# A change to a kernel

A Trainium2 kernel in raw Bass. Each change is traced through the code before it is run; then its result is given, and at the end why.

## The inputs

From the reference program:

~~~python
D_MODEL = 1024
BATCH = 1
SEQ = 256
DEPTH = 1
RET_HEADS = 4
RET_DK = 64
RET_DV = 128
RET_CHUNK = 128
RET_THETA = 10000.0
MOBA_HEADS = 8
MOBA_DH = 64
MOBA_BLOCK = 256
MOBA_TOPK = 3
MOBA_Q_CHUNK = 16
ROPE_THETA = 500000.0
ROPE_DIM = MOBA_DH // 4
RET_QK_W = RET_HEADS * RET_DK
RET_V_W = RET_HEADS * RET_DV
MOBA_W = MOBA_HEADS * MOBA_DH
D_MIX = RET_V_W + MOBA_W
D_IN = 2 * RET_QK_W + 2 * RET_V_W + 3 * MOBA_W
SPLITS = [int(v) for v in np.cumsum([RET_QK_W, RET_QK_W, RET_V_W, RET_V_W, MOBA_W, MOBA_W])]
N_EXPERTS = 32
TOP_K = 4
D_EXPERT = D_MODEL
SWIGLU_LIMIT = 7.0
SWIGLU_ALPHA = 1.702
MOE_BLOCK = 256
RMS_EPS = 1e-5
GN_EPS = 1e-6
NEG_INF = -1e30
kernel_name = "hybrid_retention_moba_moe_layer"
_drawn_inputs = setup_inputs
def setup_inputs(seed: int = 0) -> dict:
    key = jax.random.key(seed)
    ks = jax.random.split(key, 13)
    f32 = jnp.float32
    nrm = lambda k, shape, scale: jax.random.normal(k, shape, f32) * scale
    return {
        "x": nrm(ks[0], (BATCH, SEQ, D_MODEL), 1.0),
        "norm1_w": 1.0 + nrm(ks[1], (DEPTH, D_MODEL), 0.02),
        "w_in": nrm(ks[2], (DEPTH, D_MODEL, D_IN), D_MODEL ** -0.5),
        "ret_norm_w": 1.0 + nrm(ks[3], (DEPTH, RET_V_W), 0.02),
        "w_out": nrm(ks[4], (DEPTH, D_MIX, D_MODEL), D_MIX ** -0.5),
        "norm2_w": 1.0 + nrm(ks[5], (DEPTH, D_MODEL), 0.02),
        "w_router": nrm(ks[6], (DEPTH, D_MODEL, N_EXPERTS), D_MODEL ** -0.5),
        "b_router": nrm(ks[7], (DEPTH, N_EXPERTS), 0.01),
        "w1": nrm(ks[8], (DEPTH, N_EXPERTS, D_MODEL, 2 * D_EXPERT), D_MODEL ** -0.5),
        "b1": nrm(ks[9], (DEPTH, N_EXPERTS, 2 * D_EXPERT), 0.01),
        "w2": nrm(ks[10], (DEPTH, N_EXPERTS, D_EXPERT, D_MODEL), D_EXPERT ** -0.5),
        "b2": nrm(ks[11], (DEPTH, N_EXPERTS, D_MODEL), 0.01),
        "final_norm_w": 1.0 + nrm(ks[12], (D_MODEL,), 0.02),
    }
def setup_inputs(seed=0):
    import zlib
    import numpy as np
    out = dict(_drawn_inputs(seed))
    spreads = {}
    factors = {'b1': 8.0, 'b2': 8.0, 'final_norm_w': 2.884}
    for name, (base, spread) in spreads.items():
        noise = np.random.default_rng([zlib.crc32(name.encode()), seed]).standard_normal(out[name].shape)
        drawn = base * np.exp(spread * noise) if base else spread * noise
        out[name] = jnp.asarray(drawn.astype(out[name].dtype))
    for name, factor in factors.items():
        out[name] = (out[name] * factor).astype(out[name].dtype)
    return out
~~~

## The kernel

This version passes the check below. Parts that the changes do not touch are left out, as marked.

~~~python
import concourse.bass as bass
from concourse import mybir
from contextlib import ExitStack
F32 = mybir.dt.float32
BF16 = mybir.dt.bfloat16
I32 = mybir.dt.int32
ALU = mybir.AluOpType
ACT = mybir.ActivationFunctionType
AX = mybir.AxisListType
P = 128
SEQ = 256
T = SEQ // P
D = 1024
C = D // P
RET_HEADS, RET_DK, RET_DV = 4, 64, 128
MOBA_HEADS, MOBA_DH, MOBA_ROPE = 8, 64, 16
D_IN = 3072
E = 32
TOPK = 4
F = 1024
SLOTS = 64
ROUNDS = SEQ // SLOTS
BANK = 512
# ... lines 24 to 28 left out
WIN_COLS = SLOT_COLS // C
# ... lines 30 to 32 left out
W1_CHUNKS = C // 2
W2_CHUNKS = C // 4
STEP_CHUNKS = W1_CHUNKS + W2_CHUNKS
# ... lines 36 to 38 left out
ITERS = (E - PEEL - 2) // UNROLL
TURNS = UNROLL * STEP_CHUNKS // PAIRS
LAST = E - 1
BIAS_STEP, RESID_STEP, READ_STEP = 14, 20, 22
LAST_PARTS = [(0, 2), (2, 3), (3, 4)]
# ... lines 44 to 51 stand in the diff
WARM_X, WARM_WIN = 26, 12
DGE_SCRATCH = 1024
RQ, RK, RV, RG, MQ, MK, MV = 0, 256, 512, 1024, 1536, 2048, 2560
AREA_A, AREA_B, AREA_C, NAT_COLS = 0, 512, 1024, 1536
NAT_COL = [AREA_A, AREA_A + 256, AREA_B, AREA_B + 256, AREA_A, AREA_A + 256, AREA_B, AREA_B + 256,
           AREA_C, AREA_C + 256, AREA_B, AREA_B + 256]
NAT_V, NAT_RV, NAT_RG, NAT_RET, NAT_SIG = AREA_A, AREA_C, AREA_B, AREA_C, AREA_A
CHUNK_COL = [MQ, MK, MQ + 256, MK + 256, MV, MV + 256, RQ, RK, RV, RV + 256, RG, RG + 256]
FIRST_ORDER = [0, 1, 2, 3, 4, 5, 10, 9, 11, 8, 6, 7]
EARLY, EARLY_COLS = 9, 3 * 1024
WOUT_ORDER = [2, 3, 0, 1]
PLAIN = 2
COL_PAIRS = (WIN_CHUNKS - PLAIN) // 2
KH = C // 2
# ... lines 66 to 90 left out
def half_cols(half):
    return slice(half * BANK, (half + 1) * BANK)
# ... lines 93 to 104 left out
def turned_half(w, half):
    return w.rearrange("p (i h s) -> p h i s", h=2, s=4)[:, half, :, :]
def cut_count(g, n):
    return sum(len(cuts) for at, cuts in CUTS.items() if at < g) + n + 1
# ... lines 109 to 115 left out
def layer_kernel(nc, x, norm1_w, w_in, ret_norm_w, w_out, norm2_w, w_router, b_router,
# ... lines 117 to 124 left out
    with ctx:
        def sb(name, shape, dt=F32):
            return ctx.enter_context(nc.sbuf_tensor(name, shape, dt))
        def sem(name):
            return ctx.enter_context(nc.semaphore(name))
        ctx.enter_context(nc.allow_non_contiguous_dma(reason="norm weights, one element per partition and tile"))
        PS = ctx.enter_context(nc.psum_tensor("PS", [P, 8 * BANK], F32))
        def bank(b, n=1):
            return PS[:, b * BANK:(b + n) * BANK]
        ring = sb("ring", [P, SLOTS_1M, SLOT_COLS])
        cst = sb("cst", [P, KEPT_COLS])
        resid = sb("resid", [P, T, D])
        work = sb("work", [P, 12 * SEQ + 5 * SEQ])
# ... lines 138 to 148 left out
        n2w = sb("n2w", [P, C])
# ... lines 150 to 153 left out
        member = sb("member", [P, T, E], BF16)
        before_w = sb("before_w", [P, P], BF16)
        ones_w = sb("ones_w", [P, P], BF16)
        place = sb("place", [P, T, E])
        most = sb("most", [P, 1])
        most_i = sb("most_i", [1, 1], I32)
        c_at, at = {}, 0
# ... lines 161 to 163 left out
        at = 0
# ... lines 165 to 167 left out
        at = 0
# ... lines 169 to 171 left out
        ident, before, causal = (c_at[n] for n in ("ident", "before", "causal"))
        wr = c_at["wr"].rearrange("p (c e) -> p c e", c=C)
# ... lines 174 to 179 left out
        resid_v = resid[:, :, :].rearrange("p t (q i s) -> p t q s i", q=C // DEAL, s=DEAL)
        def x_cols(t, c):
            return resid_v[:, t, c // DEAL, c % DEAL, :]
        decay = c_at["decay"].rearrange("p (h n) -> p h n", h=RET_HEADS)
        slot_id = c_at["slot"]
        row_id = c_at["row"]
# ... lines 186 to 189 left out
        qkT = work[:, 0:12 * SEQ].rearrange("p (i n) -> p i n", n=SEQ)
        prob = work[:, 3072:3840].rearrange("p (s n) -> p s n", s=2)
        n1_rows = work[0:C, 3072:3200]
        probT = ring[:, HEAD_CHUNKS + 6, 768:1536].rearrange("p (s n) -> p s n", s=2)
        decayed = prob
# ... lines 195 to 201 stand in the diff
        dump_end = work[:, 0:D]
        fnw = ring[:, 2 * (ROUND_CHUNKS % PAIRS), 0:D]
        gh = work[:, 0:512].rearrange("p (c s) -> p c s", c=C)
        pick = work[:, 512:640].rearrange("p (t s) -> p t s", t=T)
        gx1 = work[:, 640:1152]
# ... lines 207 to 213 stand in the diff
        aT = work[:, 2816:3328].rearrange("p (c n) -> p c n", c=4)
        aT_last = s_sb.rearrange("p (c n) -> p c n", c=4)
        put_last = a_sb[:, 0:256]
        y_last = g_sb
        gx = g_sb
        moved_w = work[:, 1280:3328]
# ... lines 220 to 223 left out
        gatesT = scr[2 * E:3 * E, 0:SEQ]
# ... lines 225 to 231 left out
        chunk_used = sem("chunk_used")
# ... lines 233 to 249 left out
        late_in = sem("late_in")
# ... lines 251 to 300 left out
        h2T1a_ready = sem("h2T1a_ready")
        h2T1b_ready = sem("h2T1b_ready")
        wout_half_done = sem("wout_half_done")
        lT_done = sem("lT_done")
        lT_ready = sem("lT_ready")
        logits_done = sem("logits_done")
        top_ready = sem("top_ready")
        topexp_ready = sem("topexp_ready")
        member_ready = sem("member_ready")
# ... lines 310 to 314 left out
        dve_step = sem("dve_step")
        pick_ready = sem("pick_ready")
        pickg_ready = sem("pickg_ready")
        put_done = sem("put_done")
# ... lines 319 to 324 stand in the diff
        gather_done = sem("gather_done")
        bsel_ready = sem("bsel_ready")
        bias_done = sem("bias_done")
        gh0_ready = sem("gh0_ready")
        gh_ready = sem("gh_ready")
# ... lines 330 to 367 left out
        def t_part(p, i):
            cols = KH * WIN_COLS
# ... lines 370 to 385 left out
        def _(sp):
            def load_win(j, c0, c1, done):
                dst = ring[:, j, :].rearrange("p (c n) -> p c n", c=C)
                cols = slice(CHUNK_COL[j], CHUNK_COL[j] + WIN_COLS)
                sp.dma_start(dst[:, c0:c1, :], win_v[:, c0:c1, cols]).then_inc(done, 16)
            for half in range(2):
                sp.dma_start(resid[:, 0, half_cols(half)], x_v[:, 0, half_cols(half)]).then_inc(x_in[half], 16)
            load_win(0, 0, C // 2, win0_in)
            sp.dma_start(resid[:, 1, :], x_v[:, 1, :]).then_inc(x_in[2], 16)
# ... lines 395 to 406 left out
            sp.wait_ge(chunk_used, PLAIN)
# ... lines 408 to 410 left out
            for q in range(C // DEAL):
                sp.dma_start(n2w[:, DEAL * q:DEAL * (q + 1)], norm2_w[0, DEAL * q * P:DEAL * (q + 1) * P]
                             .rearrange("(p s) -> p s", s=DEAL)).then_inc(small_in, 16)
            sp.dma_start(retw, ret_norm_w.broadcast_to([P, 512])).then_inc(retw_in, 16)
            sp.dma_start(brb, b_router.broadcast_to([P, E])).then_inc(small_in, 16)
            sp.dma_start(wr.rearrange("p (q s) n -> p q (s n)", s=DEAL),
                         w_router.rearrange("l (q p s) n -> p (l q) (s n)", p=P, s=DEAL)).then_inc(small_in, 16)
# ... lines 418 to 482 left out
            def load_cut(j, k, freed):
# ... lines 484 to 486 left out
                at = 0
                for n, cut in enumerate(CUTS[freed]):
                    sp.wait_ge(early_used, cut_count(freed, n))
                    sp.dma_start(dst[:, at:cut], src[:, at:cut]).then_inc(early_in[freed], 16)
                    at = cut
# ... lines 492 to 530 left out
        def _(act):
# ... lines 532 to 559 left out
            def snap_sz(p):
                act.wait_ge(product_done, products(p, P5))
                nc.scalar.activation(nat_part(1, first_chunk(p)), bank(XYZ[p][2])[:, 0:WIN_COLS],
                                     ACT.Copy).then_inc(snap_ready, 1)
            def snap_su(p):
                act.wait_ge(product_done, products(p, P7))
                nc.scalar.activation(nat_part(1, first_chunk(p) + 1), bank(XYZ[p][0])[:, 0:WIN_COLS],
                                     ACT.Copy).then_inc(snap_ready, 1)
            def take_c21(p):
                act.wait_ge(c22_ready, p + 1)
                act.wait_ge(chunk_used, PLAIN + 2 * p + 2)
                nc.scalar.activation(nat_part(1, first_chunk(p)), bank(XYZ[p][0])[:, 0:WIN_COLS],
                                     ACT.Copy).then_inc(c21_ready, 1)
            def take_qkT(j):
                i = ROPE_ORDER.index(j)
                act.wait_ge(qkT_done, i + 1)
                nc.scalar.activation(qkT[:, QKT_TILE[j]:QKT_TILE[j] + 2, :],
                                     bank(6).rearrange("p (i n) -> p i n", i=2), ACT.Copy).then_inc(qkT_ready, 1)
            def exps(h):
                act.wait_ge(negmax_ready, h + 1)
                for t, (a, b) in enumerate(((0, P), (P, 3 * P))):
                    nc.scalar.activation(prob[:, h % 2, a:b], prob[:, h % 2, a:b], ACT.Exp,
                                         bias=stat[:, 8 + 2 * (h % 2) + t:9 + 2 * (h % 2) + t],
# ... lines 583 to 585 left out
            def take_probT(h):
# ... lines 587 to 589 left out
                nc.scalar.activation(probT[:, h % 2, :], bank(2 if h % 2 == 0 else 6)[:, 0:3 * P],
                                     ACT.Copy).then_inc(probT_ready, 1)
            def take_pv(g):
                act.wait_ge(pv_done, g + 1)
                nc.scalar.activation(mixT_moba[:, g, :], bank(3)[:, 0:SEQ], ACT.Copy).then_inc(pv_taken, 1)
# ... lines 595 to 658 left out
            def square_x2(t, half, ready):
                act.wait_ge(x2_ready, ready)
                act.wait_ge(sumsq_ready, T + 2 * t + half)
                at = 36 + 2 * t + half
                nc.scalar.activation(dump, resid[:, t, half_cols(half)], ACT.Square, scale=1.0 / 32.0,
                                     accum_out=stat[:, at:at + 1]).then_inc(sumsq_ready, 1)
# ... lines 665 to 670 left out
            for b in range(2):
                act.wait_ge(h2T_done, b + 1)
                nc.scalar.activation(h2T[:, 0, 4 * b:4 * b + 4, :], bank(b).rearrange("p (c n) -> p c n", c=4),
                                     ACT.Copy).then_inc(h2T0_ready, 1)
            square_x2(1, 0, 2)
            act.wait_ge(h2T_done, 3)
            nc.scalar.activation(h2T[:, 1, 0:4, :], bank(6).rearrange("p (c n) -> p c n", c=4),
# ... lines 678 to 683 stand in the diff
                                     bias=stat[:, 20 + t:21 + t]).then_inc(topexp_ready, 1)
            def take_rows(n):
                act.wait_ge(sig_ready, n)
                act.wait_ge(glin_ready, n)
                act.wait_ge(rows_done, n)
                nc.scalar.activation(gx, bank(4), ACT.Copy).then_inc(rows_ready, 1)
            act.wait_ge(rows_done, 1)
            nc.scalar.activation(gx1, bank(4), ACT.Copy).then_inc(rows_ready, 1)
            def expert_act(r, i, j):
# ... lines 693 to 699 left out
                if j == LAST:
                    act.wait_ge(actT_done, n + 1)
                    nc.scalar.activation(aT_last, bank(4).rearrange("p (c n) -> p c n", c=4), ACT.Copy
                                         ).then_inc(actT_ready, 1)
                    act.wait_ge(chunk_used, down_done(j, n))
                    nc.scalar.activation(y_sb, bank(5), ACT.Copy).then_inc(y_ready, 1)
                    return
                if j == E:
                    nc.scalar.activation(stat[:, 61:62], stat[:, 62:63], ACT.Sqrt)
                    act.wait_ge(chunk_used, down_done(j, n))
                    nc.scalar.activation(y_last, bank(1), ACT.Copy).then_inc(y_ready, 1)
                    return
                if j > 0:
                    act.wait_ge(chunk_used, down_done(j, n))
                    nc.scalar.activation(y_sb, bank(5), ACT.Copy).then_inc(y_ready, 1)
# ... lines 715 to 724 left out
            for t in range(T):
# ... lines 726 to 732 left out
                nc.scalar.activation(stat[:, 4 + t:5 + t], stat[:, 32 + t:33 + t], ACT.Sqrt,
                                     bias=stat[:, 60:61]).then_inc(std_ready, 1)
# ... lines 735 to 738 left out
            act.dma_start(out_v[:, 1, half_cols(0)], resid[:, 1, half_cols(0)]).then_inc(out_done, 16)
        @block.vector
        def _(dve):
            steps = [0]
            def link(ins):
                steps[0] += 1
                ins.then_inc(dve_step, 1)
                dve.wait_ge(dve_step, steps[0])
# ... lines 747 to 755 left out
            for b in range(4):
                t, c0 = b // 2, 4 * (b % 2)
                dve.wait_ge(xT_done, b + 1)
                nc.vector.tensor_tensor(hT[:, t, c0:c0 + 4, :], bank(b).rearrange("p (c n) -> p c n", c=4),
                                        w_cols(n1w, c0), ALU.mult).then_inc(hT_ready, 1)
            dve.wait_ge(sumsq_ready, T)
            nc.vector.tensor_scalar(stat[:, 2:4], stat[:, 0:2], RMS_EPS, None, ALU.add).then_inc(var_ready, 1)
# ... lines 763 to 771 left out
            for t in range(T):
                nc.vector.tensor_tensor(hn[:, t, :, :], hT[:, t, :, :],
                                        bank(7)[:, t * P:(t + 1) * P].unsqueeze(1).broadcast_to([P, C, P]),
                                        ALU.mult).then_inc(hn_ready, 1)
# ... lines 776 to 791 left out
            def make_t2(p):
# ... lines 793 to 795 left out
                nc.vector.tensor_tensor(t_part(p, 0), t_part(p, 1), win_half(j, 0), ALU.add).then_inc(t2_ready, 1)
# ... lines 797 to 822 left out
            def rope(j):
# ... lines 824 to 838 left out
                for t in range(T):
# ... lines 840 to 847 left out
                    ins = nc.vector.tensor_tensor(v[:, :, 0:dim], v[:, :, 0:dim], swapped, ALU.add)
# ... lines 849 to 866 left out
            def normalise(h):
# ... lines 868 to 873 left out
                nc.vector.tensor_scalar(prob[:, h % 2, P:3 * P], prob[:, h % 2, P:3 * P], r[:, 1:2], None,
                                        ALU.mult).then_inc(prob_ready, 1)
            def decay_scores(h):
# ... lines 877 to 881 left out
                nc.vector.tensor_tensor(decayed[:, h % 2, SEQ:SEQ + P], s[:, SEQ:SEQ + P], decay[:, h, 0:P],
                                        ALU.mult).then_inc(decayed_ready, 1)
# ... lines 884 to 960 left out
            nc.vector.tensor_scalar(gn_rstd[:, :], gn[:, :, 1], GN_EPS, None, ALU.add).then_inc(gnvar_ready, 1)
            dve.wait_ge(retw_in, 16)
            for t in range(T):
                dve.wait_ge(siglu_ready, t + 1)
                link(nc.vector.tensor_tensor(nat[:, t, NAT_RG:NAT_RG + 512], nat[:, t, NAT_RG:NAT_RG + 512], gsig[:, t, :], ALU.mult))
                ins = nc.vector.tensor_tensor(nat[:, t, NAT_RG:NAT_RG + 512], nat[:, t, NAT_RG:NAT_RG + 512], retw, ALU.mult)
# ... lines 967 to 970 left out
            for t in range(T):
                for h in range(RET_HEADS):
                    g = t * RET_HEADS + h
                    ins = nc.vector.tensor_scalar(ret[:, t, h * RET_DV:(h + 1) * RET_DV],
                                                  bank(t)[:, h * RET_DV:(h + 1) * RET_DV],
                                                  gn[:, g, 0:1], gn_rstd[:, g:g + 1], ALU.subtract, ALU.mult)
                link(ins)
                nc.vector.tensor_tensor(ret[:, t, :], ret[:, t, :], nat[:, t, NAT_RG:NAT_RG + 512],
                                        ALU.mult).then_inc(ret_ready, 1)
# ... lines 980 to 983 left out
            dve.wait_ge(small_in, 16 * (C // DEAL + 3))
            nc.vector.tensor_tensor(wr, wr, n2w[:, :].unsqueeze(2).broadcast_to([P, C, E]),
                                    ALU.mult).then_inc(wr_ready, 1)
            def rms_var(t):
                dve.wait_ge(sumsq_ready, T + 2 * t + 2)
                at = 36 + 2 * t
                nc.vector.scalar_tensor_tensor(stat[:, 2 + t:3 + t], stat[:, at:at + 1], RMS_EPS, stat[:, at + 1:at + 2],
                                               ALU.add, ALU.add).then_inc(var_ready, 1)
# ... lines 992 to 1003 stand in the diff
            def take_logits(t):
                dve.wait_ge(logits_done, t + 1)
                link(nc.vector.scalar_tensor_tensor(logits[:, t, 0:E], bank(LOGIT_BANK[t])[:, 0:E],
                                                    stat[:, 6 + t:7 + t], brb, ALU.mult, ALU.add))
                link(nc.vector.max(top[:, t, :], logits[:, t, 0:E]))
            def mark_top(t):
                link(nc.vector.memset(top[:, t, TOPK:8], -SENTINEL))
                link(nc.vector.match_replace(marked[:, t, :], top[:, t, :], logits[:, t, :], SENTINEL))
                nc.vector.tensor_scalar(member[:, t, :], marked[:, t, 0:E], SENTINEL, None,
                                        ALU.is_equal).then_inc(member_ready, 1)
                nc.vector.tensor_scalar(stat[:, 20 + t:21 + t], top[:, t, 0:1], -1.0, None,
                                        ALU.mult).then_inc(top_ready, 1)
            dve.wait_ge(wout_done, 1)
            nc.vector.tensor_tensor(resid[:, 0, :], resid[:, 0, :], bank(2, 2), ALU.add).then_inc(x2_ready, 1)
            rms_var(0)
            link(rms_reciprocal(0))
# ... lines 1020 to 1051 stand in the diff
            mark_top(1)
            dve.wait_ge(member_ready, T)
            dve.wait_ge(prefix_done, 1)
            link(make_place(1))
            make_pick_tile(0, 1).then_inc(pick_ready, 1)
# ... lines 1057 to 1060 left out
            def make_pickg(e):
                for t in range(T):
                    ins = nc.vector.tensor_scalar(pickg[:, t, :], slot_id, place[:, t, col(e)], gates[:, t, col(e)],
                                                  ALU.is_equal, ALU.mult)
                ins.then_inc(pickg_ready, 1)
            def take_gather(n):
                dve.wait_ge(gather_done, n)
                rows = gh1 if isinstance(n, int) and n == 1 else gh
                nc.vector.tensor_tensor(rows.rearrange("p (h c) s -> p h c s", h=2),
                                        bank(4).rearrange("p (c h s) -> p h c s", c=4, h=2),
                                        n2w[:, :].rearrange("p (h c) -> p h c", h=2).unsqueeze(3)
                                        .broadcast_to([P, 2, 4, SLOTS]), ALU.mult).then_inc(gh_ready, 1)
            def take_put(n):
                dve.wait_ge(put_done, n)
                nc.vector.tensor_copy(putb, bank(4)[:, 0:SEQ]).then_inc(put_ready, 1)
            def take_last_put(n):
                dve.wait_ge(put_done, n)
                nc.vector.tensor_copy(put_last, bank(0)[:, 0:SEQ]).then_inc(put_ready, 1)
            def expert_dve(r, i, j):
# ... lines 1080 to 1084 left out
                first = isinstance(r, int) and j == 0
                second = isinstance(r, int) and j == 1
                make_pickg(e)
                if j < LAST and not first:
                    dve.wait_ge(bias_done, n + 1)
# ... lines 1090 to 1092 left out
                if second:
                    dve.wait_ge(gatesT_done, 1)
                    nc.vector.tensor_copy(gatesT, bank(7)[0:E, 0:SEQ]).then_inc(gatesT_ready, 1)
                dve.wait_ge(chunk_used, up_done(j, n))
                gate_bank, lin_bank = (bank(2), bank(3)) if second else (bank(0), bank(1))
# ... lines 1098 to 1101 left out
                nc.vector.scalar_tensor_tensor(a_sb, a_sb, 1.0, g_sb, ALU.add, ALU.mult).then_inc(glin_ready, 1)
                dve.wait_ge(glin_ready, n + 1)
                dve.wait_ge(sig_ready, n + 1)
                nc.vector.tensor_tensor(a_sb, a_sb, s_sb, ALU.mult).then_inc(act_ready, 1)
# ... lines 1106 to 1108 left out
                if not first:
                    take_gather(n + 1)
                take_put(n + 1)
            def softmax(t):
                dve.wait_ge(topexp_ready, t + 1)
                link(nc.vector.scalar_tensor_tensor(gates[:, t, 0:E], marked[:, t, 0:E], SENTINEL, expl[:, t, :],
                                                    ALU.is_equal, ALU.mult))
# ... lines 1116 to 1137 stand in the diff
                    dve.wait_ge(pick_ready, r * E)
                    dve.wait_ge(pickg_ready, r * E)
                    nc.vector.tensor_scalar(place[:, :, :], place[:, :, :], -float(SLOTS), None,
                                            ALU.add).then_inc(place_ready, 1)
                    dve.wait_ge(place_ready, r)
                    dve.wait_ge(bias_done, r * E)
                    make_pick(0)
                    make_bsel(0)
# ... lines 1146 to 1155 left out
            nc.vector.tensor_tensor(resid[:, 1, half_cols(0)], bank(6), fnw[:, half_cols(0)],
                                    ALU.mult).then_inc(fnw_mixed, 1)
            final_reciprocal(0)
            for half in range(2):
                cols = half_cols(half)
                nc.vector.scalar_tensor_tensor(resid[:, 0, cols], bank(2 + half), stat[:, 6:7], fnw[:, cols],
                                               ALU.mult, ALU.mult).then_inc(out_ready, 1)
            final_reciprocal(1)
            nc.vector.scalar_tensor_tensor(resid[:, 1, half_cols(1)], bank(7), stat[:, 7:8], fnw[:, half_cols(1)],
                                           ALU.mult, ALU.mult).then_inc(out_ready, 1)
        @block.tensor
        def _(pe):
            mm = nc.tensor.matmul
# ... lines 1169 to 1174 left out
            def transpose_x(t, half):
                pe.wait_ge(x_in[half if t == 0 else 2], 16)
                for c in range(4):
                    cols = slice((4 * half + c) * P, (4 * half + c + 1) * P)
# ... lines 1179 to 1182 left out
            nc.tensor.transpose(bank(6)[:, 0:C], n1_rows, ident[0:C, 0:C]).then_inc(n1wT_done, 1)
# ... lines 1184 to 1191 left out
            def project(j):
# ... lines 1193 to 1195 left out
                last.then_inc(chunk_used, 1)
            def project_first():
# ... lines 1198 to 1209 left out
                mm(bank(7)[:, 0:SEQ], ones_f, rstd_diag, start=True, stop=True).then_inc(rb_done, 1)
                project_part(0, 1, C // 2, C).then_inc(chunk_used, 1)
# ... lines 1212 to 1268 left out
            def scores(g):
                pair = (2 * g, 2 * g + 1)
                rows = [slice(0, 64), slice(64, 128)]
# ... lines 1272 to 1314 left out
            def ret_v(h):
                pe.wait_ge(decayed_ready, h + 1)
                cols = slice(h * RET_DV, (h + 1) * RET_DV)
# ... lines 1318 to 1388 left out
            def wout_col(s, c, t, j):
                w = ring[:, WIN_CHUNKS + s, :].rearrange("p (c n) -> p c n", c=2)
                return mm(bank(2 + 4 * t + j), mixT(c)[:, t * P:(t + 1) * P], w[:, c % 2, j * BANK:(j + 1) * BANK],
                          start=(c == 4), stop=(c == 3))
# ... lines 1393 to 1395 left out
            def transpose_ret():
# ... lines 1397 to 1399 left out
                for i in range(2):
                    for a in range(2):
                        for t in range(T):
                            cols = (2 * i + a) * P
# ... lines 1404 to 1407 left out
            for s, pair in enumerate(WOUT_ORDER[0:2]):
# ... lines 1409 to 1414 left out
                last.then_inc(chunk_used, 1)
# ... lines 1416 to 1418 left out
            last_c = [(s, c) for s in (2, 3) for c in (2 * WOUT_ORDER[s], 2 * WOUT_ORDER[s] + 1)]
            for s, c in last_c:
                last = wout(s, c, 0)
            last.then_inc(wout_done, 1)
            def bias_half(half, sel, b0=0, start=True):
                for v in range(2):
# ... lines 1425 to 1436 stand in the diff
                bias_half(1, bsel, b0, start).then_inc(bias_done, 1)
            def transpose_x2(t, out, c0, c1, ready):
                pe.wait_ge(x2_ready, ready)
# ... lines 1440 to 1460 stand in the diff
                transpose_x2(0, bank(b), 4 * b, 4 * b + 4, 1)
            s, c = last_c[3]
            wout_col(s, c, 1, 0).then_inc(wout_half_done, 1)
            s, c = last_c[0]
# ... lines 1465 to 1503 stand in the diff
                    last = nc.tensor.transpose(out[:, t * P:(t + 1) * P], pickg[:, t, :], ident)
                last.then_inc(put_done, 1)
            def gather_rows(n):
                pe.wait_ge(pick_ready, n + 1)
                for t in range(T):
                    for half in range(2):
                        last = mm(bank(4)[64 * half:64 * half + 64, :], pick[:, t, :], resid[:, t, half_cols(half)],
                                  start=(t == 0), stop=(t == T - 1))
                last.then_inc(rows_done, 1)
            def turn_rows(n):
                pe.wait_ge(rows_ready, n)
                rows = gx1 if isinstance(n, int) and n == 1 else gx
                gx_v = rows.rearrange("p (i s) -> p s i", s=DEAL)
                for c in range(4):
                    last = nc.tensor.transpose(bank(4)[:, c * P:(c + 1) * P], gx_v[:, c, :], ident)
                last.then_inc(gather_done, 1)
            def combine(put, y, tiles, start=False):
                for t in tiles:
                    for half in range(2):
                        rows = slice(64 * half, 64 * half + 64)
                        last = mm(bank(2 + 4 * t + half), put[rows, t * P:(t + 1) * P], y[rows, :],
                                  start=start, stop=False, skip_group_check=True)
# ... lines 1526 to 1529 left out
            def up(r, i, j, first):
                second = isinstance(r, int) and j == 1
                rows, b0 = (gh1, 2) if second else (gh, 0)
                if second:
                    pe.wait_ge(most_ready, 1)
                for q in range(W1_CHUNKS):
                    d = pair_of(j, q)
                    if not (doubled(j, q) and q % 2):
# ... lines 1538 to 1545 stand in the diff
                            pe.wait_ge(moved_in, 16)
                        w = moved_w if moved else ring[:, 2 * d + c % 2, :]
                        for v in range(2):
# ... lines 1549 to 1555 stand in the diff
                    if first and q == 1:
                        gather_rows(1)
                    if first and q == 2:
                        turn_rows(1)
                    if second and q == 0:
                        turn_act(0, bank(5))
                    if second and q == 1:
                        put_transposes(1, bank(4))
                    if second and q == 2:
                        transpose_gates()
                        bias(1, 2, False)
            def down_part(j, k, c0, c1, aT_n, out):
                d, h = pair_of(j, k), down_chunk(j, k)
                for c in range(c0, c1):
                    for half in range(2):
                        cols = (c % 2) * D + half * BANK
                        last = mm(out[64 * half:64 * half + 64, :], aT_n[:, c, 64 * h:64 * h + 64],
                                  ring[:, 2 * d + c // 2, cols:cols + BANK],
                                  start=(h == 0 and c == 0), stop=(h == 1 and c == 3))
                return last
            def down(r, i, j, k):
# ... lines 1577 to 1584 left out
                if isinstance(r, int) and g in CUTS:
                    down_part(j, k, 0, 2, aT, bank(5)).then_inc(early_used, 1)
                    down_part(j, k, 2, 4, aT, bank(5)).then_inc(chunk_used, 1)
                    return
                down_part(j, k, 0, 4, aT, bank(5)).then_inc(chunk_used, 1)
# ... lines 1590 to 1593 left out
            def down_rest(r, i, j, k):
                pe.wait_ge(pair_full[pair_of(j, k)], pair_count(r, i, j, k))
                aT_n, out = (aT_last, bank(1)) if j == E else (aT, bank(5))
                down_part(j, k, 2, 4, aT_n, out).then_inc(chunk_used, 1)
# ... lines 1598 to 1603 left out
            def last_step(r, i):
                n = r * E + LAST
                pe.wait_ge(gh_ready, n + 1)
# ... lines 1607 to 1615 left out
            def end_step(r, i):
# ... lines 1617 to 1622 left out
                for part, (c0, c1) in enumerate(LAST_PARTS):
                    pe.wait_ge(last_in[part], 16 * (r + 1))
                    last = down_part(E, 1, c0, c1, aT_last, bank(1))
                last.then_inc(chunk_used, 1)
# ... lines 1627 to 1630 left out
            def expert_pe(r, i, j):
                if j == LAST:
                    return last_step(r, i)
                if j == E:
                    return end_step(r, i)
# ... lines 1636 to 1642 stand in the diff
                if j > 0:
                    pe.wait_ge(put_ready, n)
                gather_rows(n + 1)
                pe.wait_ge(lin_ready, n if isinstance(r, int) and j == 1 else n + 1)
                bias(n + 1)
                if j > 0:
                    pe.wait_ge(actT_ready, n)
                    for k in range(W1_CHUNKS, STEP_CHUNKS):
# ... lines 1651 to 1664 left out
                pe.wait_ge(gh_ready, n + 2)
# ... lines 1666 to 1707 left out
        half = dim // 2
# ... lines 1709 to 1730 left out
~~~

## The check

Each version is built for the chip and then run in the instruction-level simulator with its race detector on. The run must end, and the outputs must be finite and agree with the reference within bounds. A version can fail by a data race, a semaphore race, a deadlock, NaN or inf, wrong values, a read of memory that it has not written, or a refusal by the build. The simulator fills memory that was never written with NaN and refuses most reads of bytes that still belong to an earlier tile. The race detector takes semaphore waits and drains, with what follows from them, as order. Queue order serves between TensorE's matmuls and transposes, except in the row-tile case below; on another engine it does not order a compute instruction's write after an earlier compute instruction's read, whatever the distance. It also counts as data races, when nothing orders them, two engines on one PSUM bank and 32-partition quadrant, reads included; two matmuls from different row tiles of one tiling mode into one bank and quadrant; and two Pool instructions in which different Q7 cores both read or both write the same 16 partitions, the cores being counted from each operand's start partition. A wait on an engine's compute instruction covers its earlier compute instructions. Most reads of SBUF or PSUM bytes last written under another tensor's name are refused, padding included.

## Change 1, to the kernel above

~~~diff
--- before.py
+++ after.py
@@ -44,8 +44,8 @@
 END_HALVES = [(LAST, W1_CHUNKS), (LAST, W1_CHUNKS + 1), (E, 0)]
 assert PEEL + ITERS * UNROLL + 2 == E and TURNS * PAIRS == UNROLL * STEP_CHUNKS
 SENTINEL = 3.0e38
-LT_BANK, LOGIT_BANK = (3, 0), (2, 6)
-TURN0_BANK = (5, 3)
+LT_BANK, LOGIT_BANK = 3, (2, 6)
+ROWS0_BANK, TURN0_BANK = (4, 7), (5, 3)
 CUTS = {0: (1024, 2048), 1: (2048,), 2: (2048,), 3: (2048,), 4: (1024, 2048), 5: (2048,), 8: (2048,), 10: (2048,)}
 MOVED, AHEAD = 3, 3 + PAIRS
 DEAL = 4
@@ -195,7 +195,7 @@
         retw = ring[:, HEAD_CHUNKS + 6, 1536:2048]
         ret = nat[:, :, NAT_RET:NAT_RET + 512]
         h2T = work[:, 0:2048].rearrange("p (t c n) -> p t c n", t=T, c=C)
-        lT = work[:, 3072:3328].rearrange("p (t n) -> p t n", t=T)
+        lT = work[:, 3072:3200]
         b1_sb = work[0:2 * E, 3328:4352]
         b2_sb = work[2 * E:3 * E, 3328:4352]
         mixT_ret = work[:, 2048:3072].rearrange("p (c n) -> p c n", c=4)
@@ -207,7 +207,6 @@
         pickg = work[:, 640:896].rearrange("p (t s) -> p t s", t=T)
         putb = work[:, 896:1152]
         bsel = work[0:2 * E, 1152:1216]
-        bsel0 = work[0:2 * E, 896:960]
         g_sb = work[:, 1280:1792]
         a_sb = work[:, 1792:2304]
         s_sb = work[:, 2304:2816]
@@ -319,6 +318,9 @@
         put_ready = sem("put_ready")
         pick0_ready = sem("pick0_ready")
         prefix0_done = sem("prefix0_done")
+        rows0_done = sem("rows0_done")
+        rows0a_ready = sem("rows0a_ready")
+        rows0b_ready = sem("rows0b_ready")
         gather0_done = sem("gather0_done")
         rows_done = sem("rows_done")
         rows_ready = sem("rows_ready")
@@ -678,6 +680,10 @@
                                  ACT.Copy).then_inc(h2T1a_ready, 1)
             square_x2(1, 1, 4)
             std_x2(1)
+            for a in range(2):
+                act.wait_ge(rows0_done, a + 1)
+                nc.scalar.activation(gx1[0:64, a * SEQ:(a + 1) * SEQ], bank(ROWS0_BANK[a])[0:64, 0:SEQ],
+                                     ACT.Copy).then_inc(rows0a_ready, 1)
             for t in range(T):
                 act.wait_ge(top_ready, t + 1)
                 nc.scalar.activation(expl[:, t, :], logits[:, t, 0:E], ACT.Exp,
@@ -992,12 +998,9 @@
             def rms_reciprocal(t):
                 dve.wait_ge(std_ready, 2 + t)
                 return nc.vector.reciprocal(stat[:, 6 + t:7 + t], stat[:, 4 + t:5 + t])
-            def take_lT(t):
-                dve.wait_ge(lT_done, t + 1)
-                nc.vector.tensor_copy(lT[:, t, :], bank(LT_BANK[t])[:, 0:P]).then_inc(lT_ready, 1)
-            def make_bsel0():
-                nc.vector.tensor_copy(bsel0, row_id[0:2 * E, 0:1].broadcast_to([2 * E, SLOTS])
-                                      ).then_inc(bsel_ready, 1)
+            def take_lT():
+                dve.wait_ge(lT_done, 1)
+                nc.vector.tensor_copy(lT, bank(LT_BANK)[:, 0:P]).then_inc(lT_ready, 1)
             def make_bsel(e):
                 nc.vector.tensor_copy(bsel, row_id[0:2 * E, col(e)].broadcast_to([2 * E, SLOTS])
                                       ).then_inc(bsel_ready, 1)
@@ -1020,32 +1023,30 @@
             dve.wait_ge(wout_half_done, 1)
             nc.vector.tensor_tensor(resid[:, 1, half_cols(0)], resid[:, 1, half_cols(0)], bank(6),
                                     ALU.add).then_inc(x2_ready, 1)
-            take_lT(0)
+            take_lT()
             take_logits(0)
             mark_top(0)
-            make_bsel0()
             dve.wait_ge(chunk_used, HEAD_CHUNKS)
             x2_cols = resid[:, 1, half_cols(1)].rearrange("p (i s) -> p i s", s=DEAL)
             sum_cols = bank(7).rearrange("p (i s) -> p i s", s=DEAL)
             for a in (0, 2):
                 nc.vector.tensor_tensor(x2_cols[:, :, a:a + 2], x2_cols[:, :, a:a + 2], sum_cols[:, :, a:a + 2],
                                         ALU.add).then_inc(x2_ready, 1)
+            def make_place(t):
+                return nc.vector.scalar_tensor_tensor(place[:, t, 0:E], bank(2)[:, t * E:(t + 1) * E], 1.0,
+                                                      member[:, t, :], ALU.add, ALU.mult)
+            dve.wait_ge(member_ready, 1)
+            dve.wait_ge(prefix0_done, 1)
+            link(make_place(0))
             for a in range(2):
                 dve.wait_ge(h2T_done, 4 + a)
                 nc.vector.tensor_copy(h2T[:, 1, 4 + 2 * a:6 + 2 * a, :],
                                       bank(4 + a)[:, 0:2 * P].rearrange("p (c n) -> p c n", c=2)
                                       ).then_inc(h2T1b_ready, 1)
-            def make_place(t):
-                return nc.vector.scalar_tensor_tensor(place[:, t, 0:E], bank(2)[:, t * E:(t + 1) * E], 1.0,
-                                                      member[:, t, :], ALU.add, ALU.mult)
             def make_pick_tile(e, t):
                 return nc.vector.tensor_scalar(pick[:, t, :], slot_id[:, 0:SLOTS], place[:, t, col(e)],
                                                stat[:, 6 + t:7 + t], ALU.is_equal, ALU.mult)
-            dve.wait_ge(member_ready, 1)
-            dve.wait_ge(prefix0_done, 1)
-            link(make_place(0))
             rms_var(1)
-            take_lT(1)
             make_pick_tile(0, 0).then_inc(pick0_ready, 1)
             link(rms_reciprocal(1))
             take_logits(1)
@@ -1116,22 +1117,32 @@
                 link(nc.vector.reduce_sum(stat[:, 24 + t:25 + t], gates[:, t, 0:E], AX.X))
                 link(nc.vector.reciprocal(stat[:, 26 + t:27 + t], stat[:, 24 + t:25 + t]))
                 link(nc.vector.tensor_scalar(gates[:, t, 0:E], gates[:, t, 0:E], stat[:, 26 + t:27 + t], None, ALU.mult))
-            def take_gather0(half):
-                dve.wait_ge(gather0_done, half + 1)
-                return nc.vector.tensor_tensor(gh[:, 4 * half:4 * half + 4, :],
-                                               bank(TURN0_BANK[half])[:, 0:4 * SLOTS].rearrange("p (c s) -> p c s", c=4),
-                                               n2w[:, 4 * half:4 * half + 4].unsqueeze(2).broadcast_to([P, 4, SLOTS]),
-                                               ALU.mult)
-            take_gather0(0).then_inc(gh0_ready, 1)
-            take_gather0(1).then_inc(gh_ready, 1)
-            dve.wait_ge(bias_done, 1)
-            make_bsel(1)
+            def take_rows0(a):
+                dve.wait_ge(rows0_done, a + 1)
+                nc.vector.tensor_copy(gx1[64:P, a * SEQ:(a + 1) * SEQ],
+                                      bank(ROWS0_BANK[a])[64:P, 0:SEQ]).then_inc(rows0b_ready, 1)
+            def take_gather0(half, a):
+                c = 4 * half + 2 * a
+                return nc.vector.tensor_tensor(gh[:, c:c + 2, :],
+                                               bank(TURN0_BANK[a])[:, 0:2 * P].rearrange("p (c h s) -> p h c s", c=2, h=2)[:, half],
+                                               n2w[:, c:c + 2].unsqueeze(2).broadcast_to([P, 2, SLOTS]), ALU.mult)
+            take_rows0(0)
+            take_rows0(1)
+            dve.wait_ge(gather0_done, 1)
+            take_gather0(0, 0).then_inc(gh0_ready, 1)
+            dve.wait_ge(gather0_done, 2)
+            take_gather0(0, 1).then_inc(gh0_ready, 1)
+            take_gather0(1, 0).then_inc(gh0_ready, 1)
+            take_gather0(1, 1).then_inc(gh_ready, 1)
+            make_bsel(0)
             make_pick(1)
             softmax(0)
             softmax(1)
             link(nc.vector.reduce_max(most[:, :], bank(2)[:, T * E:(T + 1) * E], AX.X))
             nc.vector.tensor_copy(most_i[:, :], most[0:1, :]).then_inc(most_ready, 1)
             take_gather(1)
+            dve.wait_ge(bias_done, 1)
+            make_bsel(1)
             run_experts(dve, expert_dve, 0)
             with dve.If(read["dve"] > SLOTS):
                 with dve.Fori(1, ROUNDS) as r:
@@ -1425,12 +1436,6 @@
                     last = mm(bank(b0 + v)[64 * half:64 * half + 64, :], sel[v * E:(v + 1) * E, :],
                               turned_half(b1_sb[v * E:(v + 1) * E, :], half), start=start, stop=False)
                 return last
-            def first_bias():
-                for v in range(2):
-                    for half in range(2):
-                        last = mm(bank(v)[64 * half:64 * half + 64, :], bsel0[v * E:(v + 1) * E, :],
-                                  turned_half(b1_sb[v * E:(v + 1) * E, :], half), start=True, stop=False)
-                return last
             def bias(n, b0=0, start=True):
                 pe.wait_ge(bsel_ready, n + 1)
                 bias_half(0, bsel, b0, start)
@@ -1440,21 +1445,33 @@
                 for c in range(c0, c1):
                     last = nc.tensor.transpose(out[:, (c - c0) * P:(c - c0 + 1) * P], x_cols(t, c), ident)
                 last.then_inc(h2T_done, 1)
-            def logits_part(t, c0, c1):
-                for c in range(c0, c1):
+            def logits0_part():
+                for c in range(C):
                     g = c % 4
-                    last = mm(bank(LT_BANK[t])[g * E:(g + 1) * E, 0:P], wr[:, c, :], h2T[:, t, c, :],
+                    last = mm(bank(LT_BANK)[g * E:(g + 1) * E, 0:P], wr[:, c, :], h2T[:, 0, c, :],
                               start=(c < 4), stop=(c >= 4))
                 return last
-            def turn_logits(t):
-                pe.wait_ge(lT_ready, t + 1)
-                mm(bank(LOGIT_BANK[t])[:, 0:E], lT[:, t, :], row_id, start=True, stop=True).then_inc(logits_done, 1)
-            def gather0(t, half):
-                for c in range(4 * half, 4 * half + 4):
-                    at = (c % 4) * SLOTS
-                    last = mm(bank(TURN0_BANK[half])[:, at:at + SLOTS], x_cols(t, c), pick[:, t, :],
-                              start=(t == 0 and c % 4 == 0), stop=(t == T - 1), skip_group_check=True)
+            def turn_logits0():
+                pe.wait_ge(lT_ready, 1)
+                mm(bank(LOGIT_BANK[0])[:, 0:E], lT, row_id, start=True, stop=True).then_inc(logits_done, 1)
+            def logits1_part(c0, c1):
+                for c in range(c0, c1):
+                    last = mm(bank(LOGIT_BANK[1])[:, 0:E], h2T[:, 1, c, :], wr[:, c, :],
+                              start=(c == 0), stop=(c == C - 1))
                 return last
+            def gather0_rows(t, a):
+                for half in range(2):
+                    cols = resid[:, t, half_cols(half)].rearrange("p (i s) -> p s i", s=DEAL)[:, 2 * a:2 * a + 2, :]
+                    last = mm(bank(ROWS0_BANK[a])[64 * half:64 * half + 64, 0:SEQ], pick[:, t, :], cols,
+                              start=(t == 0), stop=(t == T - 1))
+                return last
+            def turn_rows0(a):
+                pe.wait_ge(rows0a_ready, a + 1)
+                pe.wait_ge(rows0b_ready, a + 1)
+                for s in range(2):
+                    last = nc.tensor.transpose(bank(TURN0_BANK[a])[:, s * P:(s + 1) * P],
+                                               gx1[:, (2 * a + s) * P:(2 * a + s + 1) * P], ident)
+                last.then_inc(gather0_done, 1)
             for s, c in last_c[0:3]:
                 wout_col(s, c, 1, 0)
             for b in range(2):
@@ -1465,39 +1482,38 @@
             wout_col(s, c, 1, 1)
             pe.wait_ge(wr_ready, 1)
             pe.wait_ge(h2T0_ready, 2)
-            logits_part(0, 0, 8).then_inc(lT_done, 1)
+            logits0_part().then_inc(lT_done, 1)
             s, c = last_c[1]
             wout_col(s, c, 1, 1).then_inc(chunk_used, 1)
-            turn_logits(0)
-            for s, c in last_c[2:4]:
-                last = wout_col(s, c, 1, 1)
-            last.then_inc(chunk_used, 1)
+            turn_logits0()
+            s, c = last_c[2]
+            wout_col(s, c, 1, 1)
             transpose_x2(1, bank(6), 0, 4, 2)
+            s, c = last_c[3]
+            wout_col(s, c, 1, 1).then_inc(chunk_used, 1)
             pe.wait_ge(member_ready, 1)
             mm(bank(2)[:, 0:E], before_w[:, :], member[:, 0, :], start=True, stop=True).then_inc(prefix0_done, 1)
+            pe.wait_ge(h2T1a_ready, 1)
+            logits1_part(0, 4)
             transpose_x2(1, bank(4), 4, 6, 3)
             transpose_x2(1, bank(5), 6, 8, 4)
-            pe.wait_ge(h2T1a_ready, 1)
-            logits_part(1, 0, 4)
             pe.wait_ge(h2T1b_ready, 1)
-            logits_part(1, 4, 6)
+            logits1_part(4, 6)
             pe.wait_ge(h2T1b_ready, 2)
-            logits_part(1, 6, 8).then_inc(lT_done, 1)
-            turn_logits(1)
+            logits1_part(6, 8).then_inc(logits_done, 1)
             pe.wait_ge(pick0_ready, 1)
-            for half in range(2):
-                gather0(0, half)
+            for a in range(2):
+                gather0_rows(0, a)
             pe.wait_ge(member_ready, T)
             mm(bank(2)[:, E:2 * E], ones_w[:, :], member[:, 0, :], start=True, stop=False)
             mm(bank(2)[:, E:2 * E], before_w[:, :], member[:, 1, :], start=False, stop=True)
             mm(bank(2)[:, 2 * E:3 * E], ones_w[:, :], member[:, 0, :], start=True, stop=False)
             mm(bank(2)[:, 2 * E:3 * E], ones_w[:, :], member[:, 1, :], start=False, stop=True).then_inc(prefix_done, 1)
-            pe.wait_ge(late_in, 48)
-            pe.wait_ge(bsel_ready, 1)
-            first_bias().then_inc(bias_done, 1)
             pe.wait_ge(pick_ready, 1)
-            for half in range(2):
-                gather0(1, half).then_inc(gather0_done, 1)
+            for a in range(2):
+                gather0_rows(1, a).then_inc(rows0_done, 1)
+            for a in range(2):
+                turn_rows0(a)
             def put_transposes(n, out):
                 pe.wait_ge(pickg_ready, n)
                 for t in range(T):
@@ -1538,8 +1554,12 @@
                         pe.wait_ge(pair_full[d], pair_count(r, i, j, q))
                     g = place_in_stream(j, q)
                     wait_early(r, g)
-                    if first and q == W1_CHUNKS // 2:
+                    if first and q < W1_CHUNKS - 1:
+                        pe.wait_ge(gh0_ready, q + 1)
+                    if first and q == W1_CHUNKS - 1:
                         pe.wait_ge(gh_ready, 1)
+                        pe.wait_ge(late_in, 48)
+                        bias(0, 0, False)
                     for c in (2 * q, 2 * q + 1):
                         moved = first and q == MOVED and c % 2 == 1
                         if moved:
@@ -1549,7 +1569,7 @@
                             for half in range(2):
                                 at = v * F + half * BANK
                                 last = mm(bank(b0 + v)[64 * half:64 * half + 64, :], rows[:, c, :], turned_half(w[:, v * F:(v + 1) * F], half),
-                                          start=(second and c == 0), stop=(c == C - 1))
+                                          start=((first or second) and c == 0), stop=(c == C - 1))
                                 if isinstance(r, int) and (c % 2) * SLOT_COLS + at + BANK in CUTS.get(g, ()):
                                     last.then_inc(early_used, 1)
                     last.then_inc(chunk_used, 1)
@@ -1636,7 +1656,6 @@
                 n = r * E + local_expert(i, j)
                 first = isinstance(r, int) and j == 0
                 if first:
-                    pe.wait_ge(gh0_ready, n + 1)
                     return up(r, i, j, first)
                 pe.wait_ge(gh_ready, n + 1)
                 up(r, i, j, first)
~~~

### Trace

**1. Hunks in order.**
- Constants: `LT_BANK` becomes bank 3 only. `ROWS0_BANK = (4, 7)` is new, and `TURN0_BANK` stays (5, 3).
- `lT` shrinks to work 3072:3200, and `bsel0` (896:960) goes.
- New semaphores: `rows0_done`, `rows0a_ready`, `rows0b_ready`.
- ACT: two copies from banks 4 and 7, partitions 0:64, into `gx1`, placed before the exps.
- DVE: `take_lT()` runs once, `make_bsel0` goes, and `make_place(0)` moves ahead of the h2T copies.
- DVE: `take_rows0` and four `take_gather0` calls; `make_bsel(0)` is added and `make_bsel(1)` moves.
- PE: `first_bias` goes, tile 1 logits are computed directly into bank 6, and the gather becomes rows plus transpose.
- PE: the head order changes.
- `up`: waits per chunk pair, bias at q=3, start at c=0 for the first expert. The old `gh0_ready` wait goes.

**2. Layout of the first gather.** `gather0_rows(t, a)` with a=1, half=1 reads resid columns 512 + 4i + s for s = 2, 3. That is a [128, 2, 128] moving operand and 256 output columns, on partitions 64:128 of bank 7. The copies put this in `gx1` columns 256:512. `turn_rows0(1)` transposes columns 256:384 and 384:512, so bank 3 holds [i, s'·128 + half·64 + slot]. `take_gather0(1, 1)` uses `"p (c h s) -> p h c s"` with c=2, h=2, s=64, picks half 1 and writes `gh[:, 6:8, :]`. `x_cols(t, 6)` is q=1, s=2, the same columns. For (0, 0) it gives gh 0:2, s = 0, 1. The n2w slice `c:c + 2` matches. The values are right. The 2-D output against a 3-D moving operand has the form that `bias_half` uses with `turned_half`.

**3. Tile 1 logits.** `mm(bank(6)[:, 0:E], h2T[:, 1, c, :], wr[:, c, :])` gives [token, expert] over c = 0..7, with start at 0 and stop at 7. Could a transpose between the parts clear its bits? Those go to banks 4 and 5, and the Trainium skill's PSUM page limits the clear to the bank written. Bank 6 was read by ACT before `h2T1a_ready` 1, which PE waits on. DVE's earlier read of it ends before `x2_ready` 2, which `transpose_x2(1, bank(6), ...)` awaits. `logits_done` reaches 2, as `take_logits(1)` wants.

**4. Reordered head.** PE runs turn_logits0, col last_c[2], transpose to bank 6 (`x2_ready` 2), col last_c[3] with the `chunk_used` increment, then prefix0. Is there a cycle? DVE issues x2 increment 2 before `take_lT()`, so the transpose proceeds. DVE's `wait_ge(chunk_used, HEAD_CHUNKS)` follows mark_top(0), which needs only logits_done 1. The increment after last_c[3] still comes last. Next, DVE waits for `prefix0_done` before the h2T copies. PE needs only member_ready 1 for prefix0 and issues it before the bank 4 and 5 transposes. `h2T_done` counts 1, 2, 3, 4, 5 stay in order. `lT_done` has one increment and its printed waiter asks for 1. No cycle.

**5. Banks 4 and 7.** Bank 7 holds the second wout half, read by the two x2 adds. The first gather write follows `pick0_ready` 1, issued later on DVE, so the reads are covered. Bank 4 was emptied by the copy counted in `h2T1b_ready`, awaited up to 2. Between t=0 and t=1 only bank 2 is written, so both accumulations survive. Do ACT and DVE collide on bank 4? ACT reads partitions 0:64 and DVE 64:128, which are different quadrants. PE writes bank 7 while bank 4 is read. PE's next bank 4 write is `gather_rows(1)`, after turn_rows0 awaited both rows0 semaphores to 2.

**6. Banks 5, 3, 2.** Bank 5 was freed by h2T1b_ready 2 and bank 3 by lT_ready 1. DVE reads bank 5 after gather0_done 1 while PE writes bank 3, and reads bank 3 only after count 2. Expert 0 uses banks 0 and 1, whose last readers ended at h2T0_ready 2. Banks 5, 2 and 3 return in `up` for the second expert. That follows `gh_ready` 2 from take_gather(1), issued after every take_gather0. `most_ready` holds back bank 2.

**7. The `gx1` bytes.** It is work 640:1152, over h2T tile 0 chunks 5 to 7 and tile 1 chunk 0. All those reads precede `rows0_done` on PE, and the writes to them were awaited there. ACT's next `gx1` write waits `rows_done` 1, after turn_rows0's reads. `make_pickg(0)` overwrites 640:896. DVE first passes `take_gather(1)`, hence `gather_done` 1, after the last `gx1` read. Each transpose reads 128 partitions, all written by the two copies.

**8. `gh`, `pick`, `bsel`.** `gh` 0:512 lies over h2T tile 0, read before lT_done. `pick` for expert 1 is rewritten after DVE has waited gather0_done 2, which covers gather0_rows. `bsel` 1152:1216 overlaps h2T tile 1 chunk 1, read before the same event. `make_bsel(1)` now waits bias_done 1, so bias(0) has finished reading.

**9. `up` for expert 0.** q=0 waits gh0_ready 1 (chunks 0, 1), q=1 waits 2 (chunks 2, 3), q=2 waits 3 (4, 5), q=3 waits gh_ready 1 (6, 7). The producers run in the order (0,0), (0,1), (1,0), (1,1), which matches. `start=((first or second) and c == 0)` opens banks 0 and 1 on both halves. bias(0, 0, False) adds before c=6, and c=7 stops. The bias rows are 32-row tiles, v=0 into bank 0 and v=1 into bank 1, so two such row tiles never share a bank.

**10. Deadlock around the bias.** gather_rows(1) after q=1 needs pick_ready 2. DVE gives it after make_bsel(0) without waiting on expert 0. turn_rows(1) after q=2 needs ACT's copy, `rows_ready` 1. ACT's new copies precede the exps and wait only for rows0_done. DVE reaches pick_ready 1 with no printed wait on topexp_ready. Then take_gather(1) gets gather_done 1, and bias at q=3 gets bsel_ready 1 and gives bias_done 1, which only then frees make_bsel(1). No wait points backwards.

**11. Left-out waits.** `moved_w` (1280:3328) covers h2T tile 1 and lT, and its DMA's wait is not printed. In the passing code its bytes include lT tile 1, read last by the matmul that gave logits_done 2, so a wait must rest on that event or a later one. Count 2 still covers the new reads of h2T. A wait on lT_done 2 alone would not have protected that old read. `late_in` 48 is now awaited just before bias(0), the first printed read of b1_sb. Its DMA's issue point is not shown.

**12. Weighing.** No printed line gives a race, cycle or wrong layout. The riskiest new access is the write of `gx1` over h2T tile 1 and the later pickg bytes. `act.wait_ge(rows0_done, a + 1)` and the wait in `take_gather(1)` close it. The residue is an unseen wait on a removed count. The forecast is that the version passes.

Verdict before the run: it passes the check (chance of passing: 86 in 100).

### Result

The version passed the check. It also gave the right result on a Trainium2 chip.

## Why change 1 passed

A near version failed with a data race:

~~~text
PsumBankConflict: PSUM bank conflict (core 0): PE WRITE(PS) and the earlier PE WRITE(PS) both use PSUM bank 5, partitions 0-31, and nothing orders them: the earlier instruction is PE instruction #424 and engine PE is only synchronized with PE instructions through #420. PSUM collision: two Tensor Engine matmuls from different row tiles (stationary operands at SBUF partitions 0 and 64, tiling mode 64x128) write the same PSUM bank quadrant (partitions 0-127 and 0-127) without ordering. The PE array runs different row tiles of one tiling mode concurrently; on trn2 this is NRT error 1004 (PSUM_COLLISION) at 4 or more fp32 columns per matmul and silently wrong sums at 1-2 columns.
[cut]
~~~

From that version to this one:

~~~diff
--- before.py
+++ after.py
@@ -1125,6 +1125,5 @@
                 c = 4 * half + 2 * a
                 return nc.vector.tensor_tensor(gh[:, c:c + 2, :],
-                                               bank(TURN0_BANK[a])[:, half * P:(half + 1) * P]
-                                               .rearrange("p (c s) -> p c s", c=2),
+                                               bank(TURN0_BANK[a])[:, 0:2 * P].rearrange("p (c h s) -> p h c s", c=2, h=2)[:, half],
                                                n2w[:, c:c + 2].unsqueeze(2).broadcast_to([P, 2, SLOTS]), ALU.mult)
             take_rows0(0)
@@ -1470,10 +1469,7 @@
                 pe.wait_ge(rows0a_ready, a + 1)
                 pe.wait_ge(rows0b_ready, a + 1)
-                for half in range(2):
-                    rows = slice(64 * half, 64 * half + 64)
-                    for s in range(2):
-                        at = (2 * half + s) * SLOTS
-                        last = nc.tensor.transpose(bank(TURN0_BANK[a])[:, at:at + SLOTS],
-                                                   gx1[rows, (2 * a + s) * P:(2 * a + s + 1) * P], ident[rows, rows])
+                for s in range(2):
+                    last = nc.tensor.transpose(bank(TURN0_BANK[a])[:, s * P:(s + 1) * P],
+                                               gx1[:, (2 * a + s) * P:(2 * a + s + 1) * P], ident)
                 last.then_inc(gather0_done, 1)
             for s, c in last_c[0:3]:
~~~

The easiest place to break was the turn of the gathered rows. ACT fills `gx1[0:64, ...]` and DVE fills `gx1[64:P, ...]`, so transposing each 64-row half separately would look natural. The near version did that with `gx1[rows, ...]` and `ident[rows, rows]`, writing both halves into `bank(TURN0_BANK[a])`.

Its message names stationary operands at SBUF partitions 0 and 64, mode 64x128, both writing bank 5, which is `TURN0_BANK[0]`. The pair is likely a `half=0` and a `half=1` transpose. Their output columns differed, but both covered partitions 0-127 of one bank. The skill's PSUM and TensorE pages and the message give the rule: different row tiles of one tiling mode run concurrently, and must not write one bank and quadrant without ordering. Queue order does not supply that.

Here `gx1[:, (2 * a + s) * P:(2 * a + s + 1) * P], ident` takes all 128 partitions, so no two row tiles exist. Both `rows0a_ready` and `rows0b_ready` are awaited first, so both halves are written. Each transpose now leaves half 0 in columns 0:64 and half 1 in 64:128 of its 128-column block. The reader's `"p (c h s) -> p h c s"` with `[:, half]` selects exactly that.

`gather0_rows` contracts over 128 partitions; its two halves are column tiles in different quadrants.

The trace in hindsight. The forecast was right. Steps 2 and 7 carried the decisive facts: the `p (c h s)` layout and "Each transpose reads 128 partitions". Neither tested those transposes for row tiles sharing a bank, the risk that the near version met, and step 12 ranked the `gx1` overlap highest instead.

Step 11 is false where it says "`moved_w` (1280:3328) covers h2T tile 1": tile 1 is 1024:2048, so only chunks 2 to 7, 1280:2048, are covered.

Step 11 also inferred an unprinted DMA wait, and step 10 took the increment inside the unprinted `make_pick(1)` for granted. The pass shows no fault there in the simulator, and the chip result was right, but the exact wait stays unseen.

To carry over. When a change transposes rows that were gathered in two 64-partition halves, check whether each transpose takes all 128 partitions or one half. Transposes of different row tiles of one tiling mode need ordering if they write one PSUM bank and quadrant, even at separate columns.
